# A change to a kernel

A Trainium2 kernel in raw Bass. Each change is traced through the code before it is run; then its result is given, and at the end why.

## The inputs

From the reference program:

~~~python
D_MODEL = 1024
BATCH = 1
SEQ = 256
DEPTH = 1
D_MIX = D_MODEL
LRU_WIDTH = D_MIX // 4
LRU_BLOCKS = 4
LRU_CONV = 4
LRU_C = 8.0
HG_HEADS = 4
HG_DK = 64
HG_DV = 64
HG_CHUNK = 64
ATT_HEADS = 8
ATT_HD = 64
MOBA_BLOCK = 256
MOBA_TOPK = 3
Q_BLOCK = 64
D_FF = 4 * D_MODEL
EPS = 1e-6
NEG = -1e30
TINY = 1e-30
SPLITS = (LRU_WIDTH, LRU_WIDTH,
          HG_HEADS * HG_DK, HG_HEADS * HG_DK, HG_HEADS * HG_DV, HG_HEADS * HG_DV,
          ATT_HEADS * ATT_HD, ATT_HEADS * ATT_HD, ATT_HEADS * ATT_HD)
D_IN = sum(SPLITS)
D_OUT_CAT = LRU_WIDTH + HG_HEADS * HG_DV + ATT_HEADS * ATT_HD
GLA_HEADS = 4
GLA_DK = 128
GLA_DV = 256
GLA_RANK = 16
GLA_TAU = 16.0
GLA_CHUNK = 64
GLA_QK = GLA_HEADS * GLA_DK
GLA_V = GLA_HEADS * GLA_DV
SGU_GROUPS = 8
SGU_CH = D_MODEL // SGU_GROUPS
SGU_W = SGU_GROUPS * SGU_CH
SGU_CHUNK = 128
PEER_HEADS = 8
PEER_NKEYS = 128
PEER_NEXP = PEER_NKEYS * PEER_NKEYS
PEER_DQ = 256
PEER_TOPK = 16
PEER_BLOCK = 128
IN_WIDTH = sum(IN_SIZES)
def setup_inputs(seed=0):
    out = dict(first_inputs(seed))
    for name, value in second_inputs(seed + 1).items():
        if name != "x":
            out[name + "_2"] = value
    return out
def setup_inputs(seed=0):
    import zlib
    import numpy as np
    out = dict(_drawn_inputs(seed))
    spreads = {}
    factors = {'lru_ba': 8.0,
     'lru_bx': 8.0,
     'hg_norm_w': 4.724,
     'lru_out_norm': 2.936,
     'b_ada_2': 4.011,
     'norm1_w_2': 8.0,
     'b_alpha_2': 8.0,
     'gla_norm_w_2': 8.0,
     'sgu_ln_w_2': 8.0,
     'sgu_ln_b_2': 8.0,
     'sgu_b_2': 8.0,
     'norm2_w_2': 8.0,
     'peer_w_q_2': 8.0,
     'peer_keys1_2': 8.0,
     'peer_keys2_2': 8.0,
     'peer_down_2': 8.0,
     'peer_up_2': 8.0,
     'final_norm_w_2': 2.818}
    for name, (base, spread) in spreads.items():
        noise = np.random.default_rng([zlib.crc32(name.encode()), seed]).standard_normal(out[name].shape)
        drawn = base * np.exp(spread * noise) if base else spread * noise
        out[name] = __import__('jax').numpy.asarray(drawn.astype(out[name].dtype))
    for name, factor in factors.items():
        out[name] = (out[name] * factor).astype(out[name].dtype)
    return out
~~~

## The kernel

This version passes the check below. Parts that the changes do not touch are left out, as marked.

~~~python
import concourse.bass as bass
from concourse import mybir
from concourse.alu_op_type import AluOpType as ALU
from contextlib import ExitStack
import numpy as np
F32 = mybir.dt.float32
F32R = mybir.dt.float32r
U32 = mybir.dt.uint32
BF16 = mybir.dt.bfloat16
ACT = mybir.ActivationFunctionType
AX = mybir.AxisListType
P = 128
D = 1024
T = 256
TT = T // P
# ... lines 16 to 19 left out
R = 4
# ... lines 21 to 24 left out
T_FFN = T_WOUT + N_WOUT
T_IN2_F = T_FFN + 2 * N_FFN
T_IN2_M = T_IN2_F + N_IN2_F
T_WOUT2 = T_IN2_M + N_IN2_M
T_WQ = T_WOUT2 + N_WOUT2
# ... lines 30 to 32 left out
HALF = N_PEER // 2
# ... lines 34 to 40 left out
    before = GROUPS[:GROUPS.index(group)]
    if not before or group == "peer":
        return None
    last = before[-1]
    return ("turned_xg", turn(last[:-2], 4, bank + 1)) if last in TRANSPOSES else (READ_OUT[last], bank + 1)
def acc_filled(group, bank):
    before = GROUPS[:GROUPS.index(group)]
# ... lines 48 to 74 left out
    def sync(self):
        self.eng.wait_ge(self.sem, self.n)
def build(nc, x, stream, ada, cols, rows, lru_w, hgmask, causal, alibi, iota, walr, wup, sguw, keys, out):
    ctx = ExitStack()
    with ctx:
# ... lines 80 to 82 left out
        def S(name):
            if name not in sems:
                sems[name] = ctx.enter_context(nc.semaphore(name))
            return sems[name]
# ... lines 87 to 97 left out
        st = sb("st", [P, 64])
        mod = sb("mod", [P, 32])
        arena = sb("arena", [P, 32768])
        xres = xs[:, :].rearrange("p (a d) -> p a d", a=TT)
        same_t = xs[:, 640:896].rearrange("p (a t) -> p a t", a=1)
        picks = xs[:, 0:640].bitcast(BF16).rearrange("p (s t) -> p s t", s=5)
        same = xs[:, 640:896].rearrange("p (t n) -> p t n", t=4)
        oneA = xs[:, 896:1664].bitcast(BF16).rearrange("p (r s t n) -> p r s t n", r=2, s=3, t=4)
# ... lines 106 to 109 left out
        top = [0]
        def take(n, *dims):
            a = arena[:, top[0]:top[0] + n]
            top[0] += n
            assert top[0] <= 32768, top[0]
            if len(dims) == 2:
                a = a.rearrange("p (a b) -> p a b", a=dims[0])
            if len(dims) == 3:
                a = a.rearrange("p (a b c) -> p a b c", a=dims[0], b=dims[1])
            return a
        xn = take(2048, TT, D)
        xg = take(2048, KC, T)
        tmp = take(1024)
        ones = take(128)
        neghalf = st[:, 48:56]
        gate1 = take(1024)
        gate2 = take(1024)
        shared = top[0]
        zF = take(4096, 16, T)
        zM = take(2048, TT, D)
        y = take(2048, TT, D)
        adar = take(4096, R, 1024)
        lw = take(256, 4, 64)
        sil = take(8)
        c8 = take(2)
        tiny = take(16)
        xc, la, lb_, lc, ld, gy = (take(512, 2, T) for _ in range(6))
        ri = take(1024, 4, T)
# ... lines 138 to 151 left out
        top[0] = shared
# ... lines 153 to 158 stand in the diff
        gla_w = tmp
# ... lines 160 to 165 left out
        gain = take(16)
        top[0] = shared
        pq = take(4096, 16, T)
        top[0] = 16384
# ... lines 170 to 194 left out
        def c_(name, j=None, n=1):
            a, b = COLS[name]
            return col[:, a:b] if j is None else col[:, a + j:a + j + n]
# ... lines 198 to 202 left out
        ada_full = [S(f"ada_full{s}") for s in range(R)]
        hi_done, lo_done, tile_used = S("hi_done"), S("lo_done"), S("tile_used")
        acc_ready = S("acc_ready")
        ada_used = S("ada_used")
        block = ctx.enter_context(nc.Block())
        @block.sync
        def _(sp):
            def tile(slot, row, free):
                if free is not None:
                    sp.wait_ge(lo_done, free)
                sp.dma_start(raw[:, slot, :], stream[bass.ds(row, P), :]).then_inc(raw_full[slot], 16)
# ... lines 214 to 220 left out
            sp.dma_start(tmp, rows[:, 0:D].to_broadcast([P, D])).then_inc(S("consts1_in"), 16)
            sp.dma_start(ali, alibi).then_inc(S("consts1_in"), 16)
            sp.dma_start(gate1, rows[:, 5 * D:6 * D].to_broadcast([P, D])).then_inc(S("gate1_b"), 16)
            def ada_loads(a, b):
                with sp.Fori(0, (b - a) // R) as i:
                    for u in range(R):
                        sp.wait_ge(ada_used, i * R + (a - R + u + 1))
                        sp.dma_start(adar[:, u, :], ada[bass.ds(i * (R * P) + (a + u) * P, P), :])\
                            .then_inc(ada_full[u], 16)
            with sp.Fori(0, (T_FFN - R) // R) as i:
                for u in range(R):
# ... lines 232 to 247 stand in the diff
            sp.dma_start(rw.rearrange("p a b -> p (a b)"), rows[:, 2 * D:4 * D].to_broadcast([P, 2 * D]))\
                .then_inc(S("consts2_in"), 16)
# ... lines 250 to 258 stand in the diff
            sp.dma_start(g_spill, gate2).then_inc(S("spilled"), 16)
# ... lines 260 to 263 left out
            with sp.Fori(0, (T_UP + HALF - T_WQ) // R) as i:
                for u in range(R):
                    tile(u, i * (R * P) + (T_WQ + 8 + u) * P, i * R + (T_WQ + 8 - R + u + 1))
            sp.wait_ge(S("weighted"), 2 + N_PEER)
            sp.dma_start(xs[:, :], x_spill).then_inc(S("last_in"), 16)
            sp.wait_ge(S("u_lo"), HALF)
            sp.dma_start(fin_g, g_spill).then_inc(S("last_in"), 16)
            sp.dma_start(fin_w, rows[:, 4 * D:5 * D].to_broadcast([P, D])).then_inc(S("last_in"), 16)
# ... lines 272 to 279 left out
        def _(pool):
# ... lines 281 to 289 left out
            def rstd(sem, count, src, dst, n, scale, done):
# ... lines 291 to 293 left out
                nc.gpsimd.tensor_tensor(dst, dst, neghalf[:, 0:n], ALU.pow).then_inc(done, 1)
# ... lines 295 to 321 left out
        def _(act):
            def hi(slot, group, used):
                act.wait_ge(raw_full[slot], group * 16 + 16)
                if used is not None:
                    act.wait_ge(tile_used, used)
                nc.scalar.activation(whi[:, slot, :], raw[:, slot, :], ACT.Copy).then_inc(hi_done, 1)
# ... lines 328 to 332 left out
            def sums(src, tt, n, scratch, dst, done):
                nc.scalar.activation(scratch[:, tt, 0:n], src, ACT.Square, accum_out=dst[:, tt:tt + 1])\
                    .then_inc(done, 1)
            def upper(name):
                for b in range(4):
                    act.wait_ge(S("turned_xg"), turn(name, 4, b + 1))
                    nc.scalar.activation(xh[:, 2 * b:2 * b + 2, :], xg[:, 2 * b:2 * b + 2, :], ACT.Copy)\
                        .then_inc(S("turned_hi"), 1)
            act.wait_ge(S("x_in"), 16)
            for tt in range(TT):
# ... lines 343 to 353 stand in the diff
            nc.scalar.activation(hq, zF[:, 4:6, :], ACT.Sigmoid).then_inc(S("hq_sig"), 1)
# ... lines 355 to 359 left out
            for c in range(2):
                nc.scalar.activation(ri[:, c, :], bank[4][:, c * T:(c + 1) * T], ACT.Sigmoid, bias=c_("ba", c))
# ... lines 362 to 365 left out
            for k, src in enumerate((h1, h2)):
# ... lines 367 to 369 left out
                nc.scalar.activation(src, src, ACT.Ln, bias=1.0).then_inc(S("hf_ln"), 1)
# ... lines 371 to 406 left out
            for tt in range(TT):
# ... lines 408 to 415 stand in the diff
                act.wait_ge(tile_used, used)
                if freed is not None:
                    act.wait_ge(S(done + "_lo"), freed)
                nc.scalar.activation(ua[:, slot, :], bank[4 + slot][:, 0:T], func).then_inc(S(done + "_act"), 1)
            def units(base, count, func, name):
                def his_of(i, n0):
                    for n in (base + 3 + n0 * 2, base + 4 + n0 * 2):
                        hi(n % R, i + n // R if i is not None else n // R,
                           i * R + (n + 1 - R) if i is not None else n + 1 - R)
# ... lines 425 to 428 left out
                with act.Fori(0, (count - 2) // 2) as j:
                    for u in range(2):
                        unit(u, j * 4 + (base + 4 + 2 * u), j * 2 + (u + 1), func, name)
                        his_of(j, 2 + u)
# ... lines 433 to 444 stand in the diff
                for b in range(4):
                    if b < 3:
                        act.wait_ge(acc_ready, acc_filled(group, b))
                    else:
                        act.wait_ge(tile_used, tiles_end)
                    extra = {} if sum_to is None else dict(accum_out=sum_to[:, b:b + 1])
                    last = nc.scalar.activation(dst[:, b // 2, (b % 2) * 512:(b % 2 + 1) * 512], bank[b][:, :],
                                                func, **extra)
                    last.then_inc(S(READ_OUT[group]), 1)
            his(T_IN2_F + R, T_IN2_M + 8 + R)
# ... lines 455 to 476 left out
            read_out("m_ga", T_IN2_M + 40, mga, ACT.Sigmoid)
# ... lines 478 to 484 left out
            his(T_IN2_M + 40 + R, T_IN2_M + 48 + R)
# ... lines 486 to 493 stand in the diff
            act.wait_ge(S("spilled"), 32)
            def expert_units(c, i):
                k = i * R if i is not None else 0
                act.wait_ge(tile_used, k + (T_PEER + c + 1))
                dst = arena[:, c * T:(c + 1) * T] if i is None else arena[:, bass.ds(i * (R * T) + c * T, T)]
                nc.scalar.activation(dst, bank[4 + c % 2][:, 0:T], ACT.Gelu).then_inc(S("expert_act"), 1)
                n = T_PEER + c + R
                hi(n % R, (i + n // R) if i is not None else n // R, k + (n + 1 - R))
# ... lines 502 to 514 left out
            def expert_upper(c, i, ahead=True):
# ... lines 516 to 518 left out
                src = arena[:, c * T:(c + 1) * T] if i is None else arena[:, bass.ds(i * (R * T) + c * T, T)]
                nc.scalar.activation(uh[:, c % 2, :], src, ACT.Copy).then_inc(S("u_hi"), 1)
# ... lines 521 to 523 left out
            act.wait_ge(S("weighted"), 2 + HALF)
            for c in range(R):
                expert_upper(c, None)
            with act.Fori(0, HALF // R - 1) as i:
# ... lines 528 to 530 left out
            with act.Fori(0, HALF // R - 1) as i:
                for u in range(R):
# ... lines 533 to 540 stand in the diff
            def f_tile(slot, count, dst, turned=None):
                pe.wait_ge(lo_done, count)
                for k in range(KC):
                    if turned and k % 2 == 0:
                        pe.wait_ge(S("turned_lo"), turn(turned, 4, k // 2 + 1))
                    h_, l_ = whi[:, slot, k * P:(k + 1) * P], wlo[:, slot, k * P:(k + 1) * P]
# ... lines 547 to 550 left out
            def m_tile(slot, count, ah, al, group=None, start=False, final=False):
                pe.wait_ge(lo_done, count)
                start = start or group is not None
                for b in range(4):
                    tt, half = b // 2, b % 2
                    cs = slice(half * 512, (half + 1) * 512)
                    ts = slice(tt * P, (tt + 1) * P)
# ... lines 558 to 572 left out
            def transposes(group, name, src):
                pe.wait_ge(S("unturned"), turn(name, 2, 2))
# ... lines 575 to 587 left out
                f_tile(n, n + 1, bank[4 + n][:, 0:T], None if n else "mix")
# ... lines 589 to 598 left out
            for g in range(2):
                for c in range(2):
                    for b in range(2):
                        ps = slice(64 * b, 64 * b + 64)
                        last = nc.tensor.matmul(bank[4 + g][ps, c * T:(c + 1) * T], lw[ps, 2 * g + c, :],
                                                xc[ps, c, :], start=True, stop=True)
            last.then_inc(S("lru_gates"), 1)
            ada_at = [0]
# ... lines 607 to 619 stand in the diff
            def a_scores(h):
                ps = slice(64 * (h % 2), 64 * (h % 2) + 64)
# ... lines 622 to 643 left out
            def level_scores(l):
# ... lines 645 to 649 left out
                if l == 8:
                    for c in range(2):
                        for odd in range(2):
                            ps = slice(64 * odd, 64 * odd + 64)
                            cs = slice(c * P, (c + 1) * P)
# ... lines 655 to 661 left out
                for n in range(4):
                    tt, c = n // 2, n % 2
                    for odd in range(2):
                        ps = slice(64 * odd, 64 * odd + 64)
                        cs = slice(c * T + tt * P, c * T + (tt + 1) * P)
                        last = nc.tensor.matmul(bank[4 + odd][:, n * P:(n + 1) * P], src_k[ps, cs],
                                                src_q[ps, cs], start=True, stop=True)
                        if n == 3:
                            last.then_inc(S("h_sc"), 1)
# ... lines 671 to 684 stand in the diff
            pe.wait_ge(S("lru_h"), 1)
# ... lines 686 to 691 left out
            for tt in range(TT):
                for h in range(4):
# ... lines 694 to 696 left out
                    if tt:
# ... lines 698 to 704 stand in the diff
            ada_tiles(4)
            transposes("mlp_T", "mlp", xn)
            ada_tiles(4)
            def pairs(base, count, group, name, name_of_turn):
                def m_of(slot, count_, u, ready, **kw):
                    pe.wait_ge(S(name + "_lo"), ready)
                    m_tile(slot, count_, uh[:, u, :], ul[:, u, :], **kw)
# ... lines 712 to 714 left out
                with pe.Fori(0, (count - 2) // 2) as j:
# ... lines 716 to 720 left out
                m_of(n % R, n + 1, (count - 1) % 2, count, final=True)
# ... lines 722 to 733 stand in the diff
                                        stop=(k == KC - 1))
            last.then_inc(S("alr"), 1)
            m_group(T_IN2_M, "m_sv")
# ... lines 737 to 741 left out
            m_group(T_IN2_M + 8, "m_su")
# ... lines 743 to 752 left out
            pe.wait_ge(S("sgu_done"), 4)
            pe.wait_ge(S("g_qk"), 2)
            for tt in range(TT):
# ... lines 756 to 758 left out
                last.then_inc(S("g_sc"), 1)
# ... lines 760 to 762 left out
            last.then_inc(S("g_sc"), 1)
            m_group(T_IN2_M + 32, "m_ga")
            pe.wait_ge(S("g_at"), 3)
            for tt in range(TT):
                for h in range(4):
                    dst = bank[4 + 2 * tt + h // 2][:, (h % 2) * T:(h % 2 + 1) * T]
                    last = nc.tensor.matmul(dst, AT[:, 4 * tt + h, :], mv[:, tt, h * T:(h + 1) * T],
                                            start=True, stop=(tt == 0))
                    if tt:
                        last = nc.tensor.matmul(dst, AT[:, 8 + h, :], mv[:, 0, h * T:(h + 1) * T],
                                                start=False, stop=True)
# ... lines 774 to 780 stand in the diff
            for n in range(2, R):
                pe.wait_ge(S("pq_out"), n - 1)
                f_tile((T_WQ + n) % R, T_WQ + n + 1, bank[4 + n % 2][:, 0:T])
            with pe.Fori(0, N_WQ // R - 1) as i:
                for u in range(R):
                    pe.wait_ge(S("pq_out"), i * R + (R + u - 1))
                    f_tile(u, i * R + (T_WQ + R + u + 1), bank[4 + u % 2][:, 0:T])
# ... lines 788 to 803 left out
            def weights4(q, i):
                k = i * R if i is not None else 0
                pe.wait_ge(S("onehot"), k + (q + 1))
# ... lines 807 to 844 left out
        def _(v):
            own = Steps(v, S("dve_steps"))
            tst, tsc, ttt, stt = nc.vector.tensor_tensor, nc.vector.tensor_scalar, nc.vector.tensor_tensor, \
# ... lines 848 to 851 left out
            def scaled(name, key):
                v.wait_ge(S("roots"), rooted(name))
                for tt in range(TT):
                    tsc(xn[:, tt, :], xres[:, tt, :], rs(key, tt), None, ALU.mult).then_inc(S("unturned"), 1)
            def turned(group, name, gains, shifts=None):
# ... lines 857 to 860 left out
                for b in range(4):
                    v.wait_ge(acc_ready, acc_filled(group, b))
                    for j in range(2):
                        k = 2 * b + j
                        src = bank[b][:, j * T:(j + 1) * T]
# ... lines 866 to 876 left out
            def ada_group(g):
                v.wait_ge(ada_used, 4 * (g + 1))
                if g >= 8:
                    v.wait_ge(S("gate1_b" if g < 10 else "gate2_b"), 16)
                    dst = (gate1 if g < 10 else gate2)[:, (g % 2) * 512:(g % 2 + 1) * 512]
                    ttt(dst, bank[6 + g % 2][:, :], dst, ALU.add).then_inc(S("ada_out"), 1)
                    return
                own.sync()
                diag = gate2[:, 0:512].rearrange("p (a b) -> p a b", a=4)
# ... lines 886 to 895 stand in the diff
                else:
                    v.wait_ge(tile_used, tiles_end)
            v.wait_ge(S("col_in"), 16)
            stt(tiny[:, 0:2], c_("lam"), -1.0, c_("lam"), ALU.mult, ALU.max).then_inc(S("lam_abs"), 1)
            scaled("mix", "mix")
            turned("mix_T", "mix", c_("mix"))
            v.wait_ge(S("lam_exp"), 1)
            z, s, s2, acc, m = (tiny[:, 2 * j:2 * j + 2] for j in range(5))
            own(tsc(s2, z, 2.0, None, ALU.add)); own.sync()
# ... lines 905 to 916 left out
            ttt(sil, sil, c_("c"), ALU.mult).then_inc(S("sil_done"), 1)
            def chunks(a, n, dst, j0, done, scale=None):
                with v.Fori(0, n // 2) as i:
                    for u in range(2):
                        v.wait_ge(tile_used, i * 2 + (a + u + 1))
                        d_ = dst[:, bass.ds(i * 2 + (j0 + u), 1), :]
                        src = bank[4 + u][:, 0:T].unsqueeze(1)
                        if scale is None:
                            nc.vector.tensor_copy(d_, src).then_inc(done, 1)
                        else:
                            tsc(d_, src, scale, None, ALU.mult).then_inc(done, 1)
# ... lines 928 to 949 left out
            stt(h1, f_, -1.0, f_, ALU.mult, ALU.max).then_inc(S("hf_abs"), 1)
# ... lines 951 to 959 left out
            stt(h2, hb, -1.0, hb, ALU.mult, ALU.max).then_inc(S("hf_abs"), 1)
# ... lines 961 to 963 left out
            for c in range(2):
                for tt in range(TT):
                    ts = slice(tt * P, (tt + 1) * P)
# ... lines 967 to 974 left out
            def level_diff(l):
# ... lines 976 to 979 left out
                ttt(hdec[:, l % 2, :].rearrange("p (a n) -> p a n", n=2 * h), g_,
                    g_[:, :, h - 1:h].to_broadcast([P, 256 // h, 2 * h]), ALU.subtract).then_inc(S("h_diff"), 1)
# ... lines 982 to 991 left out
            def level_acc(l):
                for odd in range(2):
# ... lines 994 to 996 left out
                    src = bank[4 + odd][:, :].rearrange("p (a b) -> p a b", a=4)
                    dst = att[:, 4 * odd:4 * odd + 4, :]
                    mk = msk[:, l:l + 1, :].bitcast(U32).to_broadcast([P, 4, P])
                    if l:
                        nc.vector.copy_predicated(dst, mk, src).then_inc(S("h_acc"), 1)
# ... lines 1002 to 1023 left out
            for l in range(8):
# ... lines 1025 to 1033 left out
                if l == 5:
                    v.wait_ge(S("h_qk"), 7)
                    ttt(hdec[:, 1, 0:256].rearrange("p (c t) -> p c t", c=2), hb[:, :, 0:P],
                        hb[:, :, P - 1:P].to_broadcast([P, 2, P]), ALU.subtract).then_inc(S("h_diff"), 1)
                level_acc(l)
                if l + 1 < 8:
# ... lines 1040 to 1046 stand in the diff
                    last.then_inc(S("la_done"), 1)
                if l == 3:
# ... lines 1049 to 1051 left out
                    stt(lc, la, 1.0, lc, ALU.add, ALU.mult).then_inc(S("lru_m2"), 1)
                if l == 5:
                    v.wait_ge(S("lru_sqrt"), 1)
                    own(ttt(ld, ld, lc, ALU.mult)); own.sync()
                    for c in range(2):
# ... lines 1057 to 1064 stand in the diff
                                      bank[4 + odd][:, 0:T].rearrange("p (a b) -> p a b", a=2))\
                    .then_inc(S("h_acc"), 1)
# ... lines 1067 to 1089 left out
            for tt in range(TT):
                yv = y[:, tt, 256:512].rearrange("p (h e) -> p h e", h=4)
                own(ttt(yv, yv, hrs[:, 4 * tt:4 * tt + 4].unsqueeze(2).to_broadcast([P, 4, 64]), ALU.mult))
            own.sync()
# ... lines 1094 to 1103 stand in the diff
                    xv = xres[:, b // 2, (b % 2) * 512:(b % 2 + 1) * 512]
                    ttt(xv, xv, bank[b][:, :], ALU.add).then_inc(S(done), 1)
# ... lines 1106 to 1113 stand in the diff
                    v.wait_ge(tile_used, used)
                nc.vector.tensor_copy(uh[:, slot, :], ua[:, slot, :]).then_inc(S(name + "_uh"), 1)
                v.wait_ge(S(name + "_uh"), n)
                ttt(ul[:, slot, :], ua[:, slot, :], uh[:, slot, :].bitcast(F32), ALU.subtract)\
                    .then_inc(S(name + "_lo"), 1)
            def hidden(base, count, name, gate):
# ... lines 1120 to 1123 left out
                with v.Fori(0, (count - 2) // 2) as j:
# ... lines 1125 to 1129 left out
            add_to_x("ffn", T_IN2_F, "x2_done")
            v.wait_ge(S("roots"), rooted("fin"))
            v.wait_ge(S("consts1_in"), 64)
# ... lines 1133 to 1146 stand in the diff
                    tsc(qk[:, bass.ds(i * 2 + u, 1), :], bank[4 + u][:, 0:T].unsqueeze(1), 128 ** -0.5, None,
                        ALU.mult).then_inc(S("qk_out"), 1)
            chunks(T_IN2_F + 4, 4, qk, 4, S("qk_out"))
            v.wait_ge(S("alr"), 1)
            nc.vector.tensor_copy(alT, bank[6][0:16, 0:T]).then_inc(S("alr_out"), 1)
            def read_out(group, tiles_end, dst, done):
                for b in range(4):
                    filled(group, b, tiles_end)
                    nc.vector.tensor_copy(dst[:, b // 2, (b % 2) * 512:(b % 2 + 1) * 512], bank[b][:, :])\
                        .then_inc(S(done), 1)
# ... lines 1157 to 1160 left out
            stt(t1, t2, -1.0, t2, ALU.mult, ALU.max).then_inc(S("z_abs"), 1)
# ... lines 1162 to 1166 left out
            ttt(sgw, sgw, caus.unsqueeze(1).to_broadcast([P, 8, P]), ALU.mult).then_inc(S("sgw_masked"), 1)
            v.wait_ge(S("roots"), rooted("sgv"))
            v.wait_ge(S("sg_mean"), 1)
            for tt in range(TT):
# ... lines 1171 to 1173 left out
                ttt(msv[:, tt, :], msv[:, tt, :], rw[:, 1, :], ALU.add).then_inc(S("sv_done"), 1)
            v.wait_ge(S("z_ln"), 1)
            own(stt(t2, t2, 0.0, t1, ALU.min, ALU.subtract)); own.sync()
            for h in range(4):
                for tt in range(TT):
                    ts = slice(tt * P, (tt + 1) * P)
                    own(nc.vector.tensor_tensor_scan(tG[:, h, ts], ones, t2[:, h, ts], 0.0, ALU.mult, ALU.add))
# ... lines 1181 to 1186 stand in the diff
            ttt(t2, t2, qk[:, 0:4, :], ALU.mult)
            ttt(t3, t3, qk[:, 4:8, :], ALU.mult).then_inc(S("g_qk"), 1)
# ... lines 1189 to 1195 stand in the diff
                        v.wait_ge(S("sgu_mm"), 2 * tt + g // 4 + 1)
                    cs = slice(g * P, (g + 1) * P)
                    last = stt(msu[:, tt, cs], bank[4 + 2 * tt + g // 4][:, (g % 4) * P:(g % 4 + 1) * P],
                               c_("sgb", g), msu[:, tt, cs], ALU.add, ALU.mult)
                    if g % 4 == 3:
                        last.then_inc(S("sgu_done"), 1)
            read_out("m_r", T_IN2_M + 32, mr, "r_out")
            for tt in range(TT):
                v.wait_ge(S("g_sc"), tt + 1)
                ttt(AT[:, 4 * tt:4 * tt + 4, :], bank[4 + tt][:, :].rearrange("p (a b) -> p a b", a=4),
                    caus.unsqueeze(1).to_broadcast([P, 4, P]), ALU.mult).then_inc(S("g_at"), 1)
            v.wait_ge(S("g_sc"), 3)
# ... lines 1208 to 1212 left out
            own(ttt(mr, mr, gla_w.unsqueeze(1).to_broadcast([P, TT, D]), ALU.mult)); own.sync()
# ... lines 1214 to 1216 left out
            for tt in range(TT):
                for h in range(4):
                    n = 4 * tt + h
# ... lines 1220 to 1231 stand in the diff
                        gate1[:, (b % 2) * 512:(b % 2 + 1) * 512], ALU.mult))
                own.sync()
                xv = xres[:, b // 2, (b % 2) * 512:(b % 2 + 1) * 512]
# ... lines 1235 to 1240 stand in the diff
                nc.vector.tensor_copy(scs[:, 4 * q:4 * q + 4, :], bank[q % 4][:, :].rearrange("p (a b) -> p a b", a=4))\
# ... lines 1242 to 1273 left out
            ttt(tg, tv, tv[:, :, 0:1].to_broadcast([P, 16, 16]), ALU.subtract).then_inc(S("top_shift"), 1)
# ... lines 1275 to 1297 left out
            ttt(tg, tg, trs.unsqueeze(2).to_broadcast([P, 16, 16]), ALU.mult).then_inc(S("chosen"), 1)
            v.wait_ge(S("chosen_T"), 1)
            tw = lambda n: same_t[:, n, :]
            own(nc.vector.tensor_copy(picks[:, 2, :], bank[7][:, 0:T])); own.sync()
            own(ttt(tw(0), bank[7][:, 0:T], picks[:, 2, :], ALU.subtract)); own.sync()
            own(nc.vector.tensor_copy(picks[:, 3, :], tw(0))); own.sync()
            own(ttt(picks[:, 4, :], tw(0), picks[:, 3, :], ALU.subtract)); own.sync()
            for j in range(2):
# ... lines 1306 to 1314 stand in the diff
                if half or q or i is not None:
                    v.wait_ge(S("onehot"), k)
                bc = lambda s_, n: picks[:, s_, ts].unsqueeze(2).to_broadcast([P, 4, n])
                ttt(same, bc(0, HALF), iot[:, HALF * half:HALF * (half + 1)].unsqueeze(1).to_broadcast([P, 4, HALF]),
# ... lines 1319 to 1337 stand in the diff
                    lower(0, None)
                    lower(1, None)
                v.wait_ge(S("expert_act"), HALF) if half == 0 else v.wait_ge(S("expert_act"), N_PEER)
# ... lines 1341 to 1355 stand in the diff
            for b in range(4):
                filled("peer", b, T_END)
                cs = slice((b % 2) * 512, (b % 2 + 1) * 512)
                own(ttt(fin_t[:, b // 2, cs], bank[b][:, :], fin_g[:, cs], ALU.mult)); own.sync()
                ttt(xres[:, b // 2, cs], xres[:, b // 2, cs], fin_t[:, b // 2, cs], ALU.add)\
                    .then_inc(S("x4_done"), 1)
# ... lines 1362 to 1376 left out
def kernel(**inputs):
# ... lines 1378 to 1405 left out
    rows = np.concatenate([a["norm_final"], a["gla_norm_w_2"][0], a["sgu_ln_w_2"][0], a["sgu_ln_b_2"][0],
# ... lines 1407 to 1437 left out
~~~

## The check

Each version is built for the chip and then run in the instruction-level simulator with its race detector on. The run must end, and the outputs must be finite and agree with the reference within bounds. A version can fail by a data race, a semaphore race, a deadlock, NaN or inf, wrong values, a read of memory that it has not written, or a refusal by the build. The simulator fills memory that was never written with NaN and refuses most reads of bytes that still belong to an earlier tile.

## Change 1, to the kernel above

~~~diff
--- before.py
+++ after.py
@@ -153,6 +153,7 @@
         qk = take(2048, 8, T)
         mv, mr, mga, mgb, msu, msv = (take(2048, TT, D) for _ in range(6))
         t1, t2, t3, tG = (take(1024, 4, T) for _ in range(4))
+        adar2 = arena[:, top[0] - 4096:top[0]].rearrange("p (r n) -> p r n", r=R)
         AT = take(1536, 12, P)
         go = take(2048, TT, D)
         rw = take(2048, 2, D)
@@ -232,16 +233,14 @@
                     tile(u, i * (R * P) + (R + u) * P, i * R + (u + 1))
             for n in range(R):
                 sp.dma_start(adar[:, n, :], ada[n * P:(n + 1) * P, :]).then_inc(ada_full[n], 16)
-            ada_loads(R, 36)
+            ada_loads(R, 24)
             for n in range(T_FFN, T_FFN + 8):
                 tile(n % R, n * P, n - R + 1)
-            sp.wait_ge(S("mod_done"), 1)
-            sp.dma_start(gate2, rows[:, 6 * D:7 * D].to_broadcast([P, D])).then_inc(S("gate2_b"), 16)
-            ada_loads(36, 44)
+            ada_loads(24, 32)
             with sp.Fori(0, (T_IN2_F - T_FFN) // R) as i:
                 for u in range(R):
                     tile(u, i * (R * P) + (T_FFN + 8 + u) * P, i * R + (T_FFN + 8 - R + u + 1))
-            ada_loads(44, 48)
+            ada_loads(32, 40)
             sp.wait_ge(S("fin_done"), 2)
             sp.dma_start(wal.rearrange("p a b -> p (a b)"), walr).then_inc(S("consts2_in"), 16)
             sp.dma_start(wupt, wup).then_inc(S("consts2_in"), 16)
@@ -250,9 +249,21 @@
             sp.dma_start(sgw.rearrange("p a b -> p (a b)"), sguw).then_inc(S("consts2_in"), 16)
             sp.dma_start(gla_w, rows[:, D:2 * D].to_broadcast([P, D])).then_inc(S("consts2_in"), 16)
             sp.dma_start(caus, causal).then_inc(S("consts2_in"), 16)
-            with sp.Fori(0, (T_WQ - T_IN2_F) // R) as i:
+            with sp.Fori(0, (T_IN2_M + 40 - T_IN2_F - 8) // R) as i:
                 for u in range(R):
                     tile(u, i * (R * P) + (T_IN2_F + 8 + u) * P, i * R + (T_IN2_F + 8 - R + u + 1))
+            sp.wait_ge(S("mod_done"), 1)
+            sp.dma_start(gate2, rows[:, 6 * D:7 * D].to_broadcast([P, D])).then_inc(S("gate2_b"), 16)
+            sp.wait_ge(S("g_sc"), 3)
+            for n in range(40, 44):
+                sp.dma_start(adar2[:, n % R, :], ada[n * P:(n + 1) * P, :]).then_inc(ada_full[n % R], 16)
+            for n in range(T_IN2_M + 40, T_WQ):
+                tile(n % R, n * P, n - R + 1)
+            for n in range(44, 48):
+                sp.wait_ge(ada_used, n - R + 1)
+                sp.dma_start(adar2[:, n % R, :], ada[n * P:(n + 1) * P, :]).then_inc(ada_full[n % R], 16)
+            for n in range(T_WQ, T_WQ + 8):
+                tile(n % R, n * P, n - R + 1)
             sp.wait_ge(S("unturned"), turn("wq", 2, 2))
             sp.dma_start(x_spill, xs[:, :]).then_inc(S("spilled"), 16)
             sp.wait_ge(S("ada_out"), 12)
@@ -343,11 +354,11 @@
                 sums(xres[:, tt, :], tt, D, xn, s_(SS["mix"]), S("squares"))
             for n in range(R):
                 hi(n, 0, None)
+            upper("mix")
             act.wait_ge(S("col_in"), 16)
             nc.scalar.activation(sil, c_("c"), ACT.Sigmoid).then_inc(S("sil_sig"), 1)
             act.wait_ge(S("lam_abs"), 1)
             nc.scalar.activation(tiny[:, 0:2], tiny[:, 0:2], ACT.Exp, scale=-1.0).then_inc(S("lam_exp"), 1)
-            upper("mix")
             his(R, T_WOUT + R)
             act.wait_ge(S("in_f"), 16)
             nc.scalar.activation(hk, zF[:, 6:8, :], ACT.Sigmoid, scale=-1.0).then_inc(S("hk_done"), 1)
@@ -408,8 +419,8 @@
                 sums(y[:, tt, 512:1024], tt, 512, xn, s_(SS["att"]), S("squares"))
             upper("y")
             his(T_WOUT + R, T_FFN + R)
-            act.wait_ge(S("x1_done"), 4)
-            for tt in range(TT):
+            for tt in range(TT):
+                act.wait_ge(S("x1_done"), 2 * tt + 2)
                 sums(xres[:, tt, :], tt, D, xn, s_(SS["mlp"]), S("squares"))
             upper("mlp")
             def unit(slot, used, freed, func, done):
@@ -433,12 +444,12 @@
                 n = base + 2 * count + 3
                 hi(n % R, n // R, n + 1 - R)
             units(T_FFN, N_FFN, ACT.Relu, "ffn")
-            act.wait_ge(S("x2_done"), 4)
-            for tt in range(TT):
+            for tt in range(TT):
+                act.wait_ge(S("x2_done"), 2 * tt + 2)
                 sums(xres[:, tt, :], tt, D, xn, s_(SS["fin"]), S("squares"))
-            act.wait_ge(S("fin_done"), 2)
             act.wait_ge(S("squares"), squared("fin"))
             for tt in range(TT):
+                act.wait_ge(S("fin_done"), tt + 1)
                 sums(xres[:, tt, :], tt, D, xn, s_(SS["n1"]), S("squares"))
             upper("in2")
             def read_out(group, tiles_end, dst, func, sum_to=None):
@@ -486,8 +497,8 @@
             read_out("m_gb", T_IN2_M + 48, mgb, ACT.Sigmoid)
             upper("merged")
             his(T_WOUT2 + R, T_WQ + R)
-            act.wait_ge(S("x3_done"), 4)
-            for tt in range(TT):
+            for tt in range(TT):
+                act.wait_ge(S("x3_done"), 2 * tt + 2)
                 sums(xres[:, tt, :], tt, D, xn, s_(SS["n2"]), S("squares"))
             upper("wq")
             his(T_WQ + R, T_PEER + R)
@@ -533,8 +544,8 @@
                     expert_upper(HALF + u, i)
             for c in range(N_PEER - R, N_PEER):
                 expert_upper(c, None, ahead=c + 2 < N_PEER)
-            act.wait_ge(S("x4_done"), 4)
-            for tt in range(TT):
+            for tt in range(TT):
+                act.wait_ge(S("x4_done"), 2 * tt + 2)
                 sums(xres[:, tt, :], tt, D, fin_o, s_(SS["last"]), S("squares"))
         @block.tensor
         def _(pe):
@@ -607,13 +618,14 @@
             def ada_tiles(count):
                 for n in range(ada_at[0], ada_at[0] + count):
                     g, m = n // 4, n % 4
+                    ring = adar if n < 40 else adar2
                     pe.wait_ge(ada_full[n % R], 16 * (n // R + 1))
                     if m == 0 and g >= 2:
                         pe.wait_ge(S("ada_out"), g - 1)
                     for j in range(2):
                         k = 2 * m + j
                         last = nc.tensor.matmul(bank[6 + g % 2][:, :], sil[:, k:k + 1].to_broadcast([P, P]),
-                                                adar[:, n % R, j * 512:(j + 1) * 512],
+                                                ring[:, n % R, j * 512:(j + 1) * 512],
                                                 start=(k == 0), stop=(k == KC - 1))
                     last.then_inc(ada_used, 1)
                 ada_at[0] += count
@@ -671,14 +683,13 @@
             pe.wait_ge(S("in_m"), 4)
             a_scores(0)
             pe.wait_ge(S("sil_done"), 1)
-            ada_tiles(7)
+            ada_tiles(4)
             a_scores(1)
             for l in range(9):
                 level_scores(l)
                 ada_tiles(1)
                 if l < 8:
                     a_turn(l)
-                    ada_tiles(1)
                     if l + 2 < 8:
                         a_scores(l + 2)
                     a_values(l)
@@ -698,7 +709,7 @@
                         last = nc.tensor.matmul(dst, attx[:, 2 * (h % 2) + h // 2, :], zM[:, 0, h * 64:(h + 1) * 64],
                                                 start=False, stop=True)
             last.then_inc(S("h_o"), 1)
-            ada_tiles(28 - ada_at[0])
+            ada_tiles(16 - ada_at[0])
             transposes("y_T", "y", y)
             ada_tiles(4)
             m_group(T_WOUT, "wout", "y")
@@ -722,12 +733,13 @@
             pairs(T_FFN, N_FFN, "ffn", "ffn", "mlp")
             ada_tiles(8)
             transposes("in2_T", "in2", xn)
+            ada_tiles(4)
             for n in range(2):
                 f_tile((T_IN2_F + n) % R, T_IN2_F + n + 1, bank[4 + n][:, 0:T], None if n else "in2")
             for n in range(2, N_IN2_F):
                 pe.wait_ge(S("qk_out"), n - 1)
                 f_tile((T_IN2_F + n) % R, T_IN2_F + n + 1, bank[4 + n % 2][:, 0:T])
-            pe.wait_ge(S("ada_out"), 12)
+            pe.wait_ge(S("ada_out"), 10)
             pe.wait_ge(S("consts2_in"), 96)
             for k in range(KC):
                 last = nc.tensor.matmul(bank[6][0:16, 0:T], wal[:, k, :], xg[:, k, :], start=(k == 0),
@@ -774,7 +786,9 @@
             last.then_inc(S("gla_o"), 1)
             m_group(T_IN2_M + 40, "m_gb")
             transposes("merged_T", "merged", go)
+            ada_tiles(4)
             m_group(T_WOUT2, "wout2", "merged")
+            ada_tiles(4)
             transposes("wq_T", "wq", xn)
             for n in range(2):
                 f_tile((T_WQ + n) % R, T_WQ + n + 1, bank[4 + n][:, 0:T], None if n else "wq")
@@ -886,10 +900,9 @@
                 ttt(diag, bank[6 + g % 2][:, :].rearrange("p (a b) -> p a b", a=4),
                     ident[:, :].unsqueeze(1).to_broadcast([P, 4, P]), ALU.mult).then_inc(S("ada_out"), 1)
                 v.wait_ge(S("ada_out"), g + 1)
-                own(nc.vector.tensor_reduce(mod[:, 4 * g:4 * g + 4], diag, AX.X, ALU.add))
-                if g == 7:
-                    own.sync()
-                    ttt(mod[:, :], mod[:, :], c_("bada"), ALU.add).then_inc(S("mod_done"), 1)
+                own(nc.vector.tensor_reduce(mod[:, 4 * g:4 * g + 4], diag, AX.X, ALU.add)); own.sync()
+                last = ttt(mod[:, 4 * g:4 * g + 4], mod[:, 4 * g:4 * g + 4], c_("bada", 4 * g, 4), ALU.add)
+                last.then_inc(S("mod_done"), 1) if g == 7 else own(last)
             def filled(group, b, tiles_end):
                 if b < 3:
                     v.wait_ge(acc_ready, acc_filled(group, b))
@@ -1040,7 +1053,6 @@
                     a_soft(l + 1)
                 head_pT(l)
                 if l == 0:
-                    ada_group(1)
                     v.wait_ge(S("ri_done"), 1)
                     for c in range(2):
                         last = tsc(la[:, c, :], ri[:, c, :], c8[:, c:c + 1], None, ALU.mult)
@@ -1057,8 +1069,8 @@
                         own(nc.vector.tensor_tensor_scan(la[:, c, :], lb_[:, c, :], ld[:, c, :], 0.0, ALU.mult, ALU.add))
                     own.sync()
                     ttt(xc, la, gy, ALU.mult).then_inc(S("lru_h"), 1)
-                if l in (2, 4, 6):
-                    ada_group(l // 2 + 1)
+                if l == 4:
+                    ada_group(1)
             for odd in range(2):
                 v.wait_ge(S("h_sc"), 17 + odd)
                 nc.vector.tensor_copy(attx[:, 2 * odd:2 * odd + 2, :],
@@ -1094,10 +1106,10 @@
             own(ttt(y[:, :, 256:512], y[:, :, 256:512], sg, ALU.mult)); own.sync()
             for tt in range(TT):
                 tsc(y[:, tt, 512:1024], y[:, tt, 512:1024], rs("att", tt), None, ALU.mult).then_inc(S("unturned"), 1)
-            ada_group(5)
-            ada_group(6)
+            ada_group(2)
+            ada_group(3)
             turned("y_T", "y", c_("ygain"))
-            ada_group(7)
+            ada_group(4)
             def add_to_x(group, tiles_end, done):
                 for b in range(4):
                     filled(group, b, tiles_end)
@@ -1106,8 +1118,8 @@
             add_to_x("wout", T_FFN, "x1_done")
             scaled("mlp", "mlp")
             turned("mlp_T", "mlp", c_("mlp"))
-            ada_group(8)
-            ada_group(9)
+            ada_group(5)
+            ada_group(6)
             def split_units(slot, name, n, used):
                 v.wait_ge(S(name + "_gated"), n)
                 if used is not None:
@@ -1133,14 +1145,14 @@
             for tt in range(TT):
                 stt(xres[:, tt, :], xres[:, tt, :], rs("fin", tt), tmp, ALU.mult, ALU.mult).then_inc(S("fin_done"), 1)
             own(stt(gain[:, 0:8], mod[:, 8:16], 1.0, c_("n1"), ALU.add, ALU.mult))
-            v.wait_ge(S("mod_done"), 1)
-            own(stt(gain[:, 8:16], mod[:, 24:32], 1.0, c_("n2"), ALU.add, ALU.mult))
             own.sync()
             v.wait_ge(S("fin_done"), 2)
             scaled("in2", "n1")
             turned("in2_T", "in2", gain[:, 0:8], mod[:, 0:8])
-            ada_group(10)
-            ada_group(11)
+            for g in (7, 8, 9):
+                ada_group(g)
+            v.wait_ge(S("mod_done"), 1)
+            own(stt(gain[:, 8:16], mod[:, 24:32], 1.0, c_("n2"), ALU.add, ALU.mult))
             with v.Fori(0, 2) as i:
                 for u in range(2):
                     v.wait_ge(tile_used, i * 2 + (T_IN2_F + u + 1))
@@ -1181,6 +1193,7 @@
             own.sync()
             v8 = lambda t_: t_.rearrange("p a (b c) -> p (a b) c", b=2)
             ttt(v8(t1), v8(tG), v8(tG)[:, :, 63:64].to_broadcast([P, 8, P]), ALU.subtract).then_inc(S("g_diff"), 1)
+            read_out("m_v", T_IN2_M + 24, mv, "v_out")
             v.wait_ge(S("g_dec"), 1)
             ttt(t1[:, :, 0:P], tG[:, :, 0:P], tG[:, :, P - 1:P].to_broadcast([P, 4, P]), ALU.subtract)\
                 .then_inc(S("g_diffx"), 1)
@@ -1189,7 +1202,6 @@
             v.wait_ge(S("g_dec"), 2)
             ttt(t1[:, :, 0:P], t1[:, :, 0:P], qk[:, 4:8, 0:P], ALU.mult)
             ttt(t1[:, :, P:T], t1[:, :, P:T], qk[:, 0:4, P:T], ALU.mult).then_inc(S("g_qk"), 1)
-            read_out("m_v", T_IN2_M + 24, mv, "v_out")
             for tt in range(TT):
                 for g in range(8):
                     if g % 4 == 0:
@@ -1220,12 +1232,15 @@
                     own(stt(go[:, tt, h * T:(h + 1) * T], bank[4 + 2 * tt + h // 2][:, (h % 2) * T:(h % 2 + 1) * T],
                             grs[:, n:n + 1], mr[:, tt, h * T:(h + 1) * T], ALU.mult, ALU.mult))
             own.sync()
-            for tt in range(TT):
-                v.wait_ge(S("gb_out"), 2 * tt + 2)
-                v.wait_ge(S("sgu_done"), 4)
-                own(ttt(msu[:, tt, :], msu[:, tt, :], mgb[:, tt, :], ALU.mult)); own.sync()
-                ttt(go[:, tt, :], go[:, tt, :], msu[:, tt, :], ALU.add).then_inc(S("unturned"), 1)
+            v.wait_ge(S("sgu_done"), 4)
+            for b in range(4):
+                tt, cs = b // 2, slice((b % 2) * 512, (b % 2 + 1) * 512)
+                v.wait_ge(S("gb_out"), b + 1)
+                own(ttt(msu[:, tt, cs], msu[:, tt, cs], mgb[:, tt, cs], ALU.mult)); own.sync()
+                last = ttt(go[:, tt, cs], go[:, tt, cs], msu[:, tt, cs], ALU.add)
+                last.then_inc(S("unturned"), 1) if b % 2 else own(last)
             turned("merged_T", "merged", None)
+            ada_group(10)
             for b in range(4):
                 filled("wout2", b, T_WQ)
                 own(ttt(msv[:, b // 2, (b % 2) * 512:(b % 2 + 1) * 512], bank[b][:, :],
@@ -1235,6 +1250,7 @@
                 ttt(xv, xv, msv[:, b // 2, (b % 2) * 512:(b % 2 + 1) * 512], ALU.add).then_inc(S("x3_done"), 1)
             scaled("wq", "n2")
             turned("wq_T", "wq", gain[:, 8:16], mod[:, 16:24])
+            ada_group(11)
             chunks(T_WQ, 16, pq, 0, S("pq_out"))
             for q in range(8):
                 v.wait_ge(S("sc_mm"), q + 1)
@@ -1306,9 +1322,9 @@
                 nc.vector.tensor_copy(picks[:, j, :], bank[6][:, j * T:(j + 1) * T]).then_inc(S("weighted"), 1)
             v.wait_ge(S("weighted"), 2)
             def tokens(q, i):
-                return slice(4 * q, 4 * q + 4) if i is None else bass.ds(i * 8 + 4 * q, 4)
+                return slice(4 * q, 4 * q + 4) if i is None else bass.ds(i * 16 + 4 * q, 4)
             def onehots(half, q, i):
-                k = (0 if i is None else i * 2) + (HALF * half + q)
+                k = (0 if i is None else i * R) + (HALF * half + q)
                 if half or q >= 2:
                     v.wait_ge(S("weights_made"), k - 1)
                 ts, slot = tokens(q, i), q % 2
@@ -1319,19 +1335,18 @@
                     ALU.is_equal).then_inc(S("same"), 1)
                 ttt(oneB[:, slot], bc(1, P), iot.unsqueeze(1).to_broadcast([P, 4, P]), ALU.is_equal)
                 v.wait_ge(S("same"), k + 1)
-                for part in range(3):
-                    last = ttt(oneA[:, slot, part], same, bc(2 + part, HALF), ALU.mult)
-                last.then_inc(S("onehot"), 1)
+                ttt(oneA[:, slot], same.unsqueeze(1).to_broadcast([P, 3, 4, HALF]),
+                    picks[:, 2:5, ts].unsqueeze(3).to_broadcast([P, 3, 4, HALF]), ALU.mult).then_inc(S("onehot"), 1)
             def weigh(half, q, i):
-                k = (0 if i is None else i * 2) + (HALF * half + q)
+                k = (0 if i is None else i * R) + (HALF * half + q)
                 v.wait_ge(S("weights_made"), k + 1)
                 dst = units3[:, HALF * half:HALF * (half + 1), tokens(q, i)]
                 ttt(dst, dst, bank[6 + q % 2][:, 0:4 * HALF].rearrange("p (t n) -> p n t", t=4), ALU.mult)\
                     .then_inc(S("weighted"), 1)
             def lower(c, i):
-                k = 0 if i is None else i * 2
+                k = 0 if i is None else i * R
                 v.wait_ge(S("u_hi"), k + (c + 1))
-                src = arena[:, c * T:(c + 1) * T] if i is None else arena[:, bass.ds(i * (2 * T) + c * T, T)]
+                src = arena[:, c * T:(c + 1) * T] if i is None else arena[:, bass.ds(i * (R * T) + c * T, T)]
                 ttt(ul[:, c % 2, :], src, uh[:, c % 2, :].bitcast(F32), ALU.subtract).then_inc(S("u_lo"), 1)
             for half in range(2):
                 if half:
@@ -1341,15 +1356,20 @@
                 onehots(half, 0, None)
                 onehots(half, 1, None)
                 weigh(half, 0, None)
-                with v.Fori(0, HALF // 2 - 1) as i:
-                    for u in range(2):
-                        onehots(half, 2 + u, i)
+                for q in range(2, R):
+                    if half:
+                        lower(q, None)
+                    onehots(half, q, None)
+                    weigh(half, q - 1, None)
+                with v.Fori(0, HALF // R - 1) as i:
+                    for u in range(R):
                         if half:
-                            lower(2 + u, i)
-                        weigh(half, 1 + u, i)
+                            lower(R + u, i)
+                        onehots(half, R + u, i)
+                        weigh(half, R - 1 + u, i)
                 weigh(half, HALF - 1, None)
-            with v.Fori(0, HALF // 2) as i:
-                for u in range(2):
+            with v.Fori(0, HALF // R) as i:
+                for u in range(R):
                     lower(HALF + u, i)
             v.wait_ge(S("last_in"), 48)
             v.wait_ge(S("last_in"), 48)
~~~

### Trace

1. Hunks in order.
- `adar2`: new view on the last 4096 words taken, which are `t1, t2, t3, tG`.
- SP: `ada_loads` become (4,24), (24,32), (32,40); tiles 40..47 go to `adar2` later; the `gate2` load moves; the weight stream is split at `T_IN2_M + 40` and `T_WQ`.
- ACT: `upper("mix")` earlier; waits on `x1..x4_done` and `fin_done` become per `tt`.
- PE: `ring` choice; new `ada_tiles` counts; `ada_out` wait 12 becomes 10.
- DVE: bias add per group; `ada_group` calls move; `gain[:, 8:16]` and `read_out("m_v")` move; the merge runs per bank; the peer loops unroll by R; `oneA` in one instruction.

2. PE tile count. `ada_tiles(4)` plus nine `ada_tiles(1)` gives 13; `16 - 13` gives 16. Then 4 after `y_T` (20), 4 before `mlp_T` (24), 4 after (28), 8 after `pairs` (36), 4 after `in2_T` (40), 4 after `merged_T` (44), 4 after `wout2` (48). The old code gave 7+9+8=24, 28, 32, 36, 40, 48, so the count is consistent. Tile n sits in slot n%4 and waits `16*(n//4+1)`; tile 40 waits 176, the eleventh load on slot 0.

3. `ada_out` waits, tile 4g needs g-1. Tile 8 is issued at l=4 and needs 1 (group 0, in lines left out). Tile 12 at l=8 needs 2: `ada_group(1)` at DVE l=4 needs `ada_used` 8, reached at PE l=3. Tile 16 needs 3 and tile 20 needs 4: groups 2 and 3 run before `turned("y_T")` and need `ada_used` 12 and 16, both reached before PE's `transposes("y_T")`. Tile 24 needs 5 (group 4, `ada_used` 20). Tile 28 needs 6 and tile 32 needs 7 (groups 5, 6; `ada_used` 24, 28). Tile 36 needs 8: group 7 follows `turned("in2_T")` and needs 32. Tile 40 needs 9, tile 44 needs 10. No cycle arises among these.

4. SP against PE. `ada_loads(4,24)` waits up to `ada_used` 20, reached before `m_group(T_WOUT)`, whose tiles were issued earlier. `ada_loads(24,32)` waits 21..28, reached before `pairs`. `ada_loads(32,40)` waits 29..36, after `pairs`; the constants follow. Each wait is met by work that needs nothing later in SP's stream.

5. Does `adar` survive until tiles 32..39 are read? `adar` lies at `shared` + 8192..12288. In the second layout `qk` is 0..2048, `mv` to 4096, `mr` to 6144, `mga` to 8192, `mgb` to 10240, `msu` to 12288. DVE waits `ada_used` 40 in `ada_group(9)` before its `qk` writes. `msu` and `mgb` are read out after `m_su` and `m_gb` matmuls, which PE issues after `wait_ge(S("ada_out"), 10)`. That wait follows completion of tile 39.

6. Weight stream indices. The new `Fori` covers `T_IN2_F+8` up to `T_IN2_M+40`; the Python loops cover up to `T_WQ` and `T_WQ+8`; the next loop starts at `T_WQ+8`. The end matches the old loop. `m_sv`, `m_su`, `m_v`, `m_r`, `m_ga` span offsets 0..40, so only `m_gb` and later wait behind `g_sc` 3. PE raises `g_sc` to 3 before `m_group(T_IN2_M + 32, "m_ga")`, using tiles already issued. Divisibility by R rests on constants left out.

7. `adar2` writes against readers of `t1, t2, t3, tG`. SP waits `g_sc` 3. PE's score matmuls follow `wait_ge(S("g_qk"), 2)`, and the second `g_qk` comes from DVE's last instruction on `t1`. The Trainium skill, page "TensorE: Matmul & The Clock Gate", states that matmuls complete in program order, so the third `g_sc` covers all score matmuls. DVE's reads of `tG` precede `g_qk` 2 in its queue; ACT's `g_dec` steps are waited on before it. No printed line touches the four buffers afterwards. Slot semaphores: loads 36..39 were consumed before `g_sc`, so 176 can only come from load 40. Loads 44..47 wait `ada_used` 41..44.

8. `gate2` load against `diag`. `diag = gate2[:, 0:512]` is last read by group 7's reduce; `own.sync()` follows, then the add raising `mod_done`. SP waits `mod_done` 1. Groups 8 and 9 return early on `gate1`. Groups 10 and 11 wait `gate2_b`. The spill waits `ada_out` 12.

9. Banks 6 and 7 in the second stage. `alr` writes bank 6 after `ada_out` 10; group 8 read bank 6 and group 9 bank 7. Tiles 40..43 write bank 6 after `transposes("merged_T")`, which waits `unturned` from the merge; that comes after DVE's `go` reads of banks 4..7 and their `own.sync()`. Tiles 44..47 write bank 7 under `ada_out` 10, already met; the same `unturned` chain covers it. Group 10 reads bank 6 while PE writes 0..3 or 7. Group 11 reads bank 7 before `chunks`; `wq` uses banks 4, 5. SP reaches loads 44..47 after issuing the `wout2` tiles, so `m_group("wout2")` is fed. The key matmul lines are left out.

10. `mod` and `gain`. `mod[:, 0:16]` gets its bias in groups 0..3, each under `own`, with the next group's `own.sync()` behind it. `mod[:, 24:32]`: group 6 is synced at group 7's start, group 7 by `mod_done`. `gain[:, 8:16]` is now under `own` without an immediate sync; the `own.sync()` calls before `turned("wq_T")` cover it.

11. ACT waits. `xres[:, 0]` is complete at count 2 (b=0,1), `xres[:, 1]` at 4. `fin_done` rises once per `tt`. DVE's overwrite of `xres` waits `roots`, as printed. `upper("mix")` depends on DVE's `turned("mix_T")`, which precedes DVE's `lam_exp` wait, so no cycle forms.

12. `read_out("m_v")` earlier. It needs PE past tile `T_IN2_M+24`, before PE's `sgu_done` and `g_qk` waits. The old position also preceded `sgu_done`; it now also precedes `g_diffx` and `g_qk`. PE waits for `g_qk` after line 752; lines 743..752 are left out. It writes only `mv`.

13. Merge. `gb_out` rises once per bank; b covers `tt=b//2`, one half. `unturned` rises at b=1 and b=3, twice as before. The b=0 add is synced by b=1's `own.sync()`.

14. Peer loop. `onehots` runs q=0,1,2,3, then `4+u` with offset 4i: k=4i+4+u, tokens `16i+4q`=4k, last k=HALF-1. Slot q%2 equals k%2. `weigh` runs 0,1,2, then 4i+3+u up to HALF-2, then HALF-1. `lower(c)` covers 0..HALF-1, then HALF+4i+u. Swapping `lower` before `onehots`: `lower(q)` needs `u_hi` q+1 from ACT, which depends on PE's up matmuls; PE's interleave is left out. ACT and PE already loop by R. The new `oneA` operands are [P,3,4,HALF]: `same` with step 0 outermost, `picks[:, 2:5, ts]` with step 0 innermost; both in SBUF from partition 0, matching `oneA[:, slot]`, after the `same` wait. The next write of `same` waits `onehot` k.

15. Weighing. No printed line gives a race, a cycle or a wrong index. The open points are PE's peer interleave and step 12's unseen lines. The riskiest new access is the DMA into `adar2` over `t1..tG`, closed by `sp.wait_ge(S("g_sc"), 3)`. The forecast is a pass.

Verdict before the run: it passes the check (chance of passing: 66 in 100).

### Result

The version failed with a data race.

~~~text
RaceCondition: Single-core race (core 0)
WRITE(arena) without proper synchronization with prior op READ(arena) which is PE instruction #2969, but this WRITE is only synchronized with PE instructions through #2959.
Prior Instruction I-3992 :  PE Matmult wait:S[ada_out]>=10 out=[dt.float32@bank7_set:[[512, 128], [1, 512]]] in=[dt.float32@arena_set+21632:[[32768, 128], [1, 512]], dt.float32@arena_set+19840:[[32768, 128], [0, 128]]] start_tensor_calc=True stop_tensor_calc=False tile_size=(128, 128) tile_position=(0, 0) 
Current Instruction I-5991 : DVE TensorTensor wait:S[acc_ready]>=48 out=[dt.float32@arena_set+19584:[[32768, 128], [1, 512]]] in=[dt.float32@bank0_set:[[512, 128], [1, 512]], dt.float32@arena_set+5248:[[32768, 128], [1, 512]]] op=AluOpType.mult  update:S[dve_steps]++1
~~~

## Trying a fix

The message sets DVE's `wout2` write to arena 19584..20095 against PE's `ada_out` 10 matmul, which reads `adar2` at 21632 and a broadcast column at 19840. Counting the `take` calls, `shared` is 7296; the first layout puts `sil` at 19840, and the second puts `msv` at 19584..21631. The new `ada_tiles(4)` after `transposes("merged_T")` and after `m_group(T_WOUT2)` read `sil` inside `msv`. Earlier `msv` writes have already destroyed its values, so a wait before the DVE write would hide a wrong operand. The trace followed `adar` but not `sil`. The silu vector must outlive both layouts. `c_("c")` in `col` has the same eight columns, and `col` still serves `c_("sgb", g)` late. Keeping the product there takes no arena space.

~~~diff
--- before.py
+++ after.py
@@ -625,5 +625,5 @@
                     for j in range(2):
                         k = 2 * m + j
-                        last = nc.tensor.matmul(bank[6 + g % 2][:, :], sil[:, k:k + 1].to_broadcast([P, P]),
+                        last = nc.tensor.matmul(bank[6 + g % 2][:, :], c_("c", k).to_broadcast([P, P]),
                                                 ring[:, n % R, j * 512:(j + 1) * 512],
                                                 start=(k == 0), stop=(k == KC - 1))
@@ -928,5 +928,5 @@
             own(tsc(c8, acc, -8.0, None, ALU.mult))
             v.wait_ge(S("sil_sig"), 1)
-            ttt(sil, sil, c_("c"), ALU.mult).then_inc(S("sil_done"), 1)
+            ttt(c_("c"), sil, c_("c"), ALU.mult).then_inc(S("sil_done"), 1)
             def chunks(a, n, dst, j0, done, scale=None):
                 with v.Fori(0, n // 2) as i:
~~~

All 48 tiles now read `col`, outside `msv`, and the `sil_done` wait still orders the product before the first. ACT's sigmoid has read `c_("c")` before DVE can use its result, so the in-place product should be safe. The risks are a left-out reader of the raw `c_("c")`, a left-out alias of `col`, and a second fault in the peer loop, whose PE interleave is not printed. A pass is likelier than not. Chance of passing: 77 in 100.

The patched version passed the check.

The run confirms that keeping the product in `col` removes the reported race and that the outputs then agree with the reference; the patched version was not run on a chip. The patch cures the fault and gives up no ada tile move and no overlap, only the raw values of `c_("c")`. Whether a left-out line reads those was a guess that the pass supports. Another place is a `sil = take(8)` before `shared = top[0]`, if the left-out `take` calls leave eight words.

## Why change 1 failed

The rule comes from the code: `top[0] = shared` hands the first stage's words out again, so no first-stage buffer may be read once its overlay is written.

In the passing kernel tiles 40..47 ran before `in2_T`, and PE waited `ada_out` 12 before `m_group(T_IN2_M, "m_sv")`.

A chip would be harmed: the `sv_done` line has already overwritten the words of `sil`, so tiles 40..47 multiply `msv` data and `gate2` comes out wrong on every schedule (not run).

The trace in hindsight. Step 5 asked "Does `adar` survive until tiles 32..39 are read?" and step 7 cleared `adar2`. Both concern the matmul's second operand. No step visited the first, `sil[:, k:k + 1]`, which stands in the same hunk as `ring`.

Step 5 had the offsets: `adar` and `msu` both end at `shared` + 12288. One step further gives `lw` at 12288..12544 and `sil` at 12544..12552, inside `msv` at 12288..14336. The printed `sv_done` write and the `wout2` write to `msv` would then have shown stale contents and an unordered write.

Step 9 placed tiles 40..47 correctly but checked only their PSUM banks and their loads. Step 15's "No printed line gives a race, a cycle or a wrong index" is false. The tile counts and waits in steps 2 to 4 recount correctly.

To carry over. When an instruction moves past a point where an arena is re-carved (`top[0] = shared`), compute the offset of every operand it reads, small broadcast vectors included, and find which later buffer overlays each one and who writes it.
